# Later steps for the norm and gating tail of each head in the HGRN software pipeline, with the engines' step walks extended to match

A Trainium2 kernel in raw Bass, reviewed for correctness before it was run.

## The reference

~~~python
import jax, jax.numpy as jnp
from jax import lax
import numpy as np
D_MODEL = 1024
BATCH = 1
SEQ = 512
DEPTH = 1
CHUNK = 64
POOL_WIDTH = 1024
POOL_WINDOWS = (2, 4, 8, 16)
POOL_GROUPS = len(POOL_WINDOWS)
POOL_GROUP_WIDTH = POOL_WIDTH // POOL_GROUPS
HGRN_WIDTH = 1024
HGRN_EXPAND = 128
HGRN_HEADS = HGRN_WIDTH // HGRN_EXPAND
HGRN_HEAD_V = HGRN_WIDTH // HGRN_HEADS
MIX_WIDTH = POOL_WIDTH + HGRN_WIDTH
IN_WIDTH = 2 * POOL_WIDTH + 4 * HGRN_WIDTH
EPS = 1e-6
def rms_norm(x, w):
    xf = x.astype(jnp.float32)
    xf = xf * lax.rsqrt(jnp.mean(xf * xf, axis=-1, keepdims=True) + EPS)
    return xf * w.astype(jnp.float32)
def multiscale_pool(u, pool_w, pool_scale):
    B, S, _ = u.shape
    cs = jnp.cumsum(u, axis=1)
    count = jnp.arange(1, S + 1, dtype=jnp.float32)[None, :, None]
    outs = []
    for g, w in enumerate(POOL_WINDOWS):
        lo, hi = g * POOL_GROUP_WIDTH, (g + 1) * POOL_GROUP_WIDTH
        cs_g = cs[..., lo:hi]
        prev = jnp.pad(cs_g, ((0, 0), (w, 0), (0, 0)))[:, :S]
        mean = (cs_g - prev) / jnp.minimum(count, float(w))
        outs.append(mean - u[..., lo:hi])
    d = jnp.stack(outs, axis=2)
    y = jnp.einsum('bsgc,gcd->bsgd', d, pool_w.astype(jnp.float32))
    return y.reshape(B, S, POOL_WIDTH) * pool_scale.astype(jnp.float32)
def _to_chunks(t):
    B, S, H, D = t.shape
    return t.reshape(B, S // CHUNK, CHUNK, H, D).transpose(1, 0, 3, 2, 4)
def hgrn2_chunkwise(q, log_f, k, v):
    B, S, H, dk = q.shape
    dv = v.shape[-1]
    causal = jnp.tril(jnp.ones((CHUNK, CHUNK), dtype=bool))[:, :, None]
    def step(state, xs):
        qc, lfc, kc, vc = xs
        b = jnp.cumsum(lfc, axis=2)
        o_inter = jnp.einsum('bhtk,bhkv->bhtv', qc * jnp.exp(b), state)
        diff = b[:, :, :, None, :] - b[:, :, None, :, :]
        decay = jnp.exp(jnp.where(causal, diff, -jnp.inf))
        attn = jnp.einsum('bhtk,bhsk,bhtsk->bhts', qc, kc, decay)
        o_intra = jnp.einsum('bhts,bhsv->bhtv', attn, vc)
        b_last = b[:, :, -1, :]
        k_dec = kc * jnp.exp(b_last[:, :, None, :] - b)
        new_state = jnp.exp(b_last)[..., None] * state + jnp.einsum('bhsk,bhsv->bhkv', k_dec, vc)
        return new_state, o_inter + o_intra
    state0 = jnp.zeros((B, H, dk, dv), jnp.float32)
    _, o = lax.scan(step, state0, (_to_chunks(q), _to_chunks(log_f), _to_chunks(k), _to_chunks(v)))
    return o.transpose(1, 0, 3, 2, 4).reshape(B, S, H, dv)
def first_inputs(seed: int = 0) -> dict:
    key = jax.random.key(seed)
    ks = jax.random.split(key, 12)
    f32 = jnp.float32
    x = jax.random.normal(ks[0], (BATCH, SEQ, D_MODEL), f32)
    c = jax.random.normal(ks[1], (BATCH, D_MODEL), f32)
    norm_pre_w = 1.0 + 0.05 * jax.random.normal(ks[2], (DEPTH, D_MODEL), f32)
    ada_w = 0.5 * D_MODEL ** -0.5 * jax.random.normal(ks[3], (DEPTH, D_MODEL, 3 * D_MODEL), f32)
    ada_b = 0.01 * jax.random.normal(ks[4], (DEPTH, 3 * D_MODEL), f32)
    w_in = D_MODEL ** -0.5 * jax.random.normal(ks[5], (DEPTH, D_MODEL, IN_WIDTH), f32)
    pool_w = POOL_GROUP_WIDTH ** -0.5 * jax.random.normal(
        ks[6], (DEPTH, POOL_GROUPS, POOL_GROUP_WIDTH, POOL_GROUP_WIDTH), f32)
    pool_scale = 1.0 + 0.05 * jax.random.normal(ks[7], (DEPTH, POOL_WIDTH), f32)
    hgrn_lower_bounds = 0.5 * jax.random.normal(ks[8], (DEPTH, HGRN_WIDTH), f32)
    hgrn_norm_w = 1.0 + 0.05 * jax.random.normal(ks[9], (DEPTH, HGRN_HEAD_V), f32)
    w_out = MIX_WIDTH ** -0.5 * jax.random.normal(ks[10], (DEPTH, MIX_WIDTH, D_MODEL), f32)
    norm_post_w = 1.0 + 0.05 * jax.random.normal(ks[11], (DEPTH, D_MODEL), f32)
    return {"x": x, "c": c, "norm_pre_w": norm_pre_w, "ada_w": ada_w, "ada_b": ada_b,
            "w_in": w_in, "pool_w": pool_w, "pool_scale": pool_scale,
            "hgrn_lower_bounds": hgrn_lower_bounds, "hgrn_norm_w": hgrn_norm_w,
            "w_out": w_out, "norm_post_w": norm_post_w}
def first_block(x, c, norm_pre_w, ada_w, ada_b, w_in, pool_w, pool_scale,
              hgrn_lower_bounds, hgrn_norm_w, w_out, norm_post_w):
    B, S, D = x.shape
    f32 = jnp.float32
    lb_sm = jax.nn.softmax(hgrn_lower_bounds.astype(f32), axis=0)
    lower_bounds = jnp.cumsum(lb_sm, axis=0) - lb_sm[0]
    silu_c = jax.nn.silu(c.astype(f32))
    h_res = x.astype(f32)
    for l in range(DEPTH):
        mod = silu_c @ ada_w[l].astype(f32) + ada_b[l].astype(f32)
        shift, scale, gate = jnp.split(mod[:, None, :], 3, axis=-1)
        h = rms_norm(h_res, norm_pre_w[l]) * (1.0 + scale) + shift
        z = h @ w_in[l].astype(f32)
        u_pool, g_pool, q, f_pre, i_in, g_h = jnp.split(
            z, np.cumsum([POOL_WIDTH, POOL_WIDTH, HGRN_WIDTH, HGRN_WIDTH, HGRN_WIDTH]), axis=-1)
        pool_out = multiscale_pool(u_pool, pool_w[l], pool_scale[l]) * jax.nn.silu(g_pool)
        lb = lower_bounds[l]
        f = lb + (1.0 - lb) * jax.nn.sigmoid(f_pre)
        log_f = jnp.log(f)
        k = 1.0 - f
        heads = lambda t, d: t.reshape(B, S, HGRN_HEADS, d)
        o = hgrn2_chunkwise(heads(q, HGRN_EXPAND), heads(log_f, HGRN_EXPAND),
                            heads(k, HGRN_EXPAND), heads(i_in, HGRN_HEAD_V))
        o = rms_norm(o, hgrn_norm_w[l]) * jax.nn.silu(heads(g_h, HGRN_HEAD_V))
        hgrn_out = o.reshape(B, S, HGRN_WIDTH)
        y = jnp.concatenate([pool_out, hgrn_out], axis=-1) @ w_out[l].astype(f32)
        h_res = h_res + gate * rms_norm(y, norm_post_w[l])
    return h_res.astype(x.dtype)
GRID_W = 64
CTX_LEN = 256
D_MIX = D_MODEL
C_CONV = D_MIX // 2
CONV_K = 31
N_HEADS = 8
QK_NOPE = 64
QK_ROPE = 32
V_DIM = 64
Q_LORA = 384
KV_LORA = 256
D_FF = 2816
FFN_K = 3
Q_BLOCK = 128
ROPE_THETA = 10000.0
LN_EPS = 1e-5
ALPHA = (2 * DEPTH) ** 0.25
BETA = (8 * DEPTH) ** -0.25
D_IN = 2 * C_CONV + Q_LORA + KV_LORA + QK_ROPE
SOFTMAX_SCALE = (QK_NOPE + QK_ROPE) ** -0.5
def layer_norm(x, g=None, b=None):
    xf = x.astype(jnp.float32)
    mu = xf.mean(-1, keepdims=True)
    var = jnp.square(xf - mu).mean(-1, keepdims=True)
    y = (xf - mu) * lax.rsqrt(var + LN_EPS)
    if g is not None:
        y = y * g.astype(jnp.float32) + b.astype(jnp.float32)
    return y.astype(x.dtype)
def rms_norm_2(x, g):
    xf = x.astype(jnp.float32)
    y = xf * lax.rsqrt(jnp.square(xf).mean(-1, keepdims=True) + LN_EPS) * g.astype(jnp.float32)
    return y.astype(x.dtype)
def dwconv(x, w, b):
    k = w.shape[0]
    y = lax.conv_general_dilated(x, w[:, None, :], window_strides=(1,),
                                 padding=[(k // 2, k // 2)],
                                 dimension_numbers=('NWC', 'WIO', 'NWC'),
                                 feature_group_count=x.shape[-1])
    return y + b
def axial_rope_tables(n, dtype):
    rows = n // GRID_W
    row = jnp.repeat(jnp.arange(rows), GRID_W)
    col = jnp.tile(jnp.arange(GRID_W), rows)
    n_freq = QK_ROPE // 4
    inv = ROPE_THETA ** (-jnp.arange(n_freq, dtype=jnp.float32) / n_freq)
    ang = jnp.concatenate([row[:, None] * inv, col[:, None] * inv], axis=-1)
    return jnp.cos(ang).astype(dtype), jnp.sin(ang).astype(dtype)
def apply_rope(x, cos, sin):
    half = x.shape[-1] // 2
    x1, x2 = x[..., :half], x[..., half:]
    return jnp.concatenate([x1 * cos - x2 * sin, x2 * cos + x1 * sin], axis=-1)
def mixer_inputs(h, w_in):
    z = h @ w_in
    return jnp.split(z, [2 * C_CONV, 2 * C_CONV + Q_LORA, 2 * C_CONV + Q_LORA + KV_LORA], axis=-1)
def conformer_conv(u, dw_w, dw_b, ln_g, ln_b):
    a, gte = jnp.split(u, 2, axis=-1)
    v = a * jax.nn.sigmoid(gte)
    v = dwconv(v, dw_w, dw_b)
    return jax.nn.silu(layer_norm(v, ln_g, ln_b))
def mla_queries(cq, q_norm_g, w_uq, cos, sin):
    b, n = cq.shape[:2]
    q = (rms_norm_2(cq, q_norm_g) @ w_uq).reshape(b, n, N_HEADS, QK_NOPE + QK_ROPE)
    q_nope, q_rope = q[..., :QK_NOPE], q[..., QK_NOPE:]
    if cos is not None:
        q_rope = apply_rope(q_rope, cos[:, None, :], sin[:, None, :])
    return q_nope, q_rope
def mla_keys_values(ckv, kr, kv_norm_g, w_ukv, cos, sin):
    b, n = ckv.shape[:2]
    kv = (rms_norm_2(ckv, kv_norm_g) @ w_ukv).reshape(b, n, N_HEADS, QK_NOPE + V_DIM)
    k_nope, v = kv[..., :QK_NOPE], kv[..., QK_NOPE:]
    k_rope = kr if cos is None else apply_rope(kr, cos, sin)
    return k_nope, k_rope, v
def attend(q_nope, q_rope, k_nope, k_rope, v):
    s = (jnp.einsum('bqhd,bkhd->bhqk', q_nope, k_nope)
         + jnp.einsum('bqhr,bkr->bhqk', q_rope, k_rope)).astype(jnp.float32) * SOFTMAX_SCALE
    p = jax.nn.softmax(s, axis=-1).astype(v.dtype)
    return jnp.einsum('bhqk,bkhd->bqhd', p, v)
def attend_blocked(q_nope, q_rope, k_nope, k_rope, v):
    b, n = q_nope.shape[:2]
    nb = n // Q_BLOCK
    qn = q_nope.reshape(b, nb, Q_BLOCK, N_HEADS, QK_NOPE).transpose(1, 0, 2, 3, 4)
    qr = q_rope.reshape(b, nb, Q_BLOCK, N_HEADS, QK_ROPE).transpose(1, 0, 2, 3, 4)
    out = lax.map(lambda qs: attend(qs[0], qs[1], k_nope, k_rope, v), (qn, qr))
    return out.transpose(1, 0, 2, 3, 4).reshape(b, n, N_HEADS, V_DIM)
def merge_groups(conv_out, attn_out, w_o, b_o):
    b, n = conv_out.shape[:2]
    cat = jnp.concatenate([conv_out, attn_out.reshape(b, n, N_HEADS * V_DIM)], axis=-1)
    return cat @ w_o + b_o
def conv_ffn(h, w_up, dw_w, dw_b, w_down, b_down):
    u = dwconv(h @ w_up, dw_w, dw_b)
    g, val = jnp.split(u, 2, axis=-1)
    return (jax.nn.silu(g) * val) @ w_down + b_down
def second_inputs(seed: int = 0) -> dict:
    key = jax.random.key(seed)
    ks = jax.random.split(key, 32)
    L = DEPTH
    def nrm(k, shape, s):
        return s * jax.random.normal(k, shape, jnp.float32)
    return {
        'x': nrm(ks[0], (BATCH, SEQ, D_MODEL), 1.0),
        'c': nrm(ks[1], (BATCH, D_MODEL), 1.0),
        'ctx': nrm(ks[2], (BATCH, CTX_LEN, D_MODEL), 1.0),
        'c_ctx': nrm(ks[3], (D_MODEL,), 1.0),
        'w_ada': nrm(ks[4], (L, D_MODEL, 6 * D_MODEL), D_MODEL ** -0.5),
        'b_ada': nrm(ks[5], (L, 6 * D_MODEL), 0.02),
        'w_in': nrm(ks[6], (L, D_MODEL, D_IN), D_MODEL ** -0.5),
        'conv_dw_w': nrm(ks[7], (L, CONV_K, C_CONV), CONV_K ** -0.5),
        'conv_dw_b': nrm(ks[8], (L, C_CONV), 0.02),
        'conv_ln_g': 1.0 + nrm(ks[9], (L, C_CONV), 0.05),
        'conv_ln_b': nrm(ks[10], (L, C_CONV), 0.02),
        'q_norm_g': 1.0 + nrm(ks[11], (L, Q_LORA), 0.05),
        'w_uq': nrm(ks[12], (L, Q_LORA, N_HEADS * (QK_NOPE + QK_ROPE)), Q_LORA ** -0.5),
        'kv_norm_g': 1.0 + nrm(ks[13], (L, KV_LORA), 0.05),
        'w_ukv': nrm(ks[14], (L, KV_LORA, N_HEADS * (QK_NOPE + V_DIM)), KV_LORA ** -0.5),
        'w_o': nrm(ks[15], (L, D_MIX, D_MODEL), BETA * D_MIX ** -0.5),
        'b_o': nrm(ks[16], (L, D_MODEL), 0.02),
        'ln1_g': 1.0 + nrm(ks[17], (L, D_MODEL), 0.05),
        'ln1_b': nrm(ks[18], (L, D_MODEL), 0.02),
        'w_up': nrm(ks[19], (L, D_MODEL, 2 * D_FF), D_MODEL ** -0.5),
        'ffn_dw_w': nrm(ks[20], (L, FFN_K, 2 * D_FF), FFN_K ** -0.5),
        'ffn_dw_b': nrm(ks[21], (L, 2 * D_FF), 0.02),
        'w_down': nrm(ks[22], (L, D_FF, D_MODEL), BETA * D_FF ** -0.5),
        'b_down': nrm(ks[23], (L, D_MODEL), 0.02),
        'ln2_g': 1.0 + nrm(ks[24], (L, D_MODEL), 0.05),
        'ln2_b': nrm(ks[25], (L, D_MODEL), 0.02),
    }
def second_block(x, c, ctx, c_ctx, w_ada, b_ada, w_in, conv_dw_w, conv_dw_b, conv_ln_g, conv_ln_b,
              q_norm_g, w_uq, kv_norm_g, w_ukv, w_o, b_o, ln1_g, ln1_b,
              w_up, ffn_dw_w, ffn_dw_b, w_down, b_down, ln2_g, ln2_b):
    n = x.shape[1]
    cos, sin = axial_rope_tables(n, x.dtype)
    x = layer_norm(x)
    ctx = layer_norm(ctx)
    for i in range(DEPTH):
        last = i == DEPTH - 1
        mod = jax.nn.silu(c) @ w_ada[i] + b_ada[i]
        sh1, sc1, g1, sh2, sc2, g2 = jnp.split(mod[:, None, :], 6, axis=-1)
        modc = jax.nn.silu(c_ctx) @ w_ada[i] + b_ada[i]
        sh1c, sc1c, g1c, sh2c, sc2c, g2c = jnp.split(modc, 6)
        u_c, cq_c, ckv_c, kr_c = mixer_inputs(ctx * (1 + sc1c) + sh1c, w_in[i])
        k_nope_c, k_rope_c, v_c = mla_keys_values(ckv_c, kr_c, kv_norm_g[i], w_ukv[i], None, None)
        u_l, cq_l, ckv_l, kr_l = mixer_inputs(x * (1 + sc1) + sh1, w_in[i])
        k_nope_l, k_rope_l, v_l = mla_keys_values(ckv_l, kr_l, kv_norm_g[i], w_ukv[i], cos, sin)
        q_nope_l, q_rope_l = mla_queries(cq_l, q_norm_g[i], w_uq[i], cos, sin)
        attn_l = attend_blocked(q_nope_l, q_rope_l,
                                jnp.concatenate([k_nope_c, k_nope_l], axis=1),
                                jnp.concatenate([k_rope_c, k_rope_l], axis=1),
                                jnp.concatenate([v_c, v_l], axis=1))
        conv_l = conformer_conv(u_l, conv_dw_w[i], conv_dw_b[i], conv_ln_g[i], conv_ln_b[i])
        y_l = merge_groups(conv_l, attn_l, w_o[i], b_o[i])
        x_mid = layer_norm(ALPHA * x + g1 * y_l, ln1_g[i], ln1_b[i])
        if not last:
            q_nope_c, q_rope_c = mla_queries(cq_c, q_norm_g[i], w_uq[i], None, None)
            attn_c = attend(q_nope_c, q_rope_c, k_nope_c, k_rope_c, v_c)
            conv_c = conformer_conv(u_c, conv_dw_w[i], conv_dw_b[i], conv_ln_g[i], conv_ln_b[i])
            y_c = merge_groups(conv_c, attn_c, w_o[i], b_o[i])
            ctx = layer_norm(ALPHA * ctx + g1c * y_c, ln1_g[i], ln1_b[i])
            f_c = conv_ffn(ctx * (1 + sc2c) + sh2c, w_up[i], ffn_dw_w[i], ffn_dw_b[i], w_down[i], b_down[i])
            ctx = layer_norm(ALPHA * ctx + g2c * f_c, ln2_g[i], ln2_b[i])
        f_l = conv_ffn(x_mid * (1 + sc2) + sh2, w_up[i], ffn_dw_w[i], ffn_dw_b[i], w_down[i], b_down[i])
        x = layer_norm(ALPHA * x_mid + g2 * f_l, ln2_g[i], ln2_b[i])
    return x
def setup_inputs(seed=0):
    out = dict(first_inputs(seed))
    for name, value in second_inputs(seed + 1).items():
        if name != "x":
            out[name + "_2"] = value
    return out
def reference(
    x, c, norm_pre_w, ada_w, ada_b, w_in, pool_w, pool_scale, hgrn_lower_bounds, hgrn_norm_w,
    w_out, norm_post_w, c_2, ctx_2, c_ctx_2, w_ada_2, b_ada_2, w_in_2, conv_dw_w_2, conv_dw_b_2,
    conv_ln_g_2, conv_ln_b_2, q_norm_g_2, w_uq_2, kv_norm_g_2, w_ukv_2, w_o_2, b_o_2, ln1_g_2,
    ln1_b_2, w_up_2, ffn_dw_w_2, ffn_dw_b_2, w_down_2, b_down_2, ln2_g_2, ln2_b_2,
):
    x = first_block(
        x, c, norm_pre_w, ada_w, ada_b, w_in, pool_w, pool_scale, hgrn_lower_bounds,
        hgrn_norm_w, w_out, norm_post_w,
    )
    return second_block(
        x, c_2, ctx_2, c_ctx_2, w_ada_2, b_ada_2, w_in_2, conv_dw_w_2, conv_dw_b_2, conv_ln_g_2,
        conv_ln_b_2, q_norm_g_2, w_uq_2, kv_norm_g_2, w_ukv_2, w_o_2, b_o_2, ln1_g_2, ln1_b_2,
        w_up_2, ffn_dw_w_2, ffn_dw_b_2, w_down_2, b_down_2, ln2_g_2, ln2_b_2,
    )
_drawn_inputs = setup_inputs
def setup_inputs(seed=0):
    import zlib
    import numpy as np
    out = dict(_drawn_inputs(seed))
    spreads = {}
    factors = {'ada_b': 4.357,
     'pool_scale': 5.366,
     'hgrn_norm_w': 4.186,
     'norm_post_w': 3.524,
     'ctx_2': 7.958,
     'b_ada_2': 3.485,
     'conv_dw_b_2': 8.0,
     'conv_ln_g_2': 7.4,
     'conv_ln_b_2': 40.026,
     'q_norm_g_2': 8.0,
     'kv_norm_g_2': 8.0,
     'b_o_2': 5.389,
     'ln1_b_2': 2.683,
     'ffn_dw_b_2': 8.0,
     'b_down_2': 5.698,
     'ln2_b_2': 2.823}
    for name, (base, spread) in spreads.items():
        noise = np.random.default_rng([zlib.crc32(name.encode()), seed]).standard_normal(out[name].shape)
        drawn = base * np.exp(spread * noise) if base else spread * noise
        out[name] = __import__('jax').numpy.asarray(drawn.astype(out[name].dtype))
    for name, factor in factors.items():
        out[name] = (out[name] * factor).astype(out[name].dtype)
    return out
~~~

## The kernel before

This version passed the check below.

Parts that the change does not touch are left out, as marked.

~~~python
import numpy as np
from contextlib import ExitStack
import concourse.bass as bass
from concourse import mybir
F32 = mybir.dt.float32
F32R = mybir.dt.float32r
U8 = mybir.dt.uint8
ALU = mybir.AluOpType
ACTF = mybir.ActivationFunctionType
AX = mybir.AxisListType
MUL, ADD, SUB = ALU.mult, ALU.add, ALU.subtract
S = 512
D = 1024
EPS1 = 1e-6
EPS2 = 1e-5
ALPHA = 2 ** 0.25
SCALE = 96 ** -0.5
NCTX = 256
NKEY = NCTX + S
PARAMS = [("c", 8), ("norm_pre_w", 8), ("ada_b", 24), ("pool_scale", 8), ("hgrn_lower_bounds", 8),
          ("hgrn_norm_w", 1), ("norm_post_w", 8), ("c_2", 8), ("c_ctx_2", 8), ("conv_dw_b_2", 4),
          ("conv_ln_g_2", 4), ("conv_ln_b_2", 4), ("q_norm_g_2", 3), ("kv_norm_g_2", 2), ("b_o_2", 8),
          ("ln1_g_2", 8), ("ln1_b_2", 8), ("b_ada_2", 48), ("ffn_dw_b_2", 44), ("b_down_2", 8),
          ("ln2_g_2", 8), ("ln2_b_2", 8), ("conv_dw_w_2", 124), ("ffn_dw_w_2", 132)]
NPAR = sum(n for _, n in PARAMS)
# ... lines 26 to 177 left out
LAY = stream_layout()
OFFS, at_ = [], 0
BLOCKS = []
LAST_BLOCK = {}
# ... lines 182 to 192 left out
NRAW, NW = 3, 4
FIRST_ADA = [n for n, it in enumerate(LAY) if it[0] == "a" and it[1][0] == "ada_w" and it[2] < 4]
LATER_ADA = [n for n, it in enumerate(LAY) if it[0] == "a" and n not in FIRST_ADA]
# ... lines 196 to 240 left out
ADA_PLAN = ada_plan()
class Sems:
    def __init__(self, nc, ctx):
        def sem(name):
            return Sem(ctx.enter_context(nc.semaphore(name)))
# ... lines 246 to 271 left out
def build_in(nc, ctx, A, out, consts, masks):
    def sb(name, shape, dt=F32, c=ctx):
        return c.enter_context(nc.sbuf_tensor(name, shape, dt))
    S_ = Sems(nc, ctx)
    EV, AX = (S_.a_ev, S_.v_ev), (S_.a_ax, S_.v_ax, S_.v_s)
    IDN = sb("IDN", [128, 128])
    ONES = sb("ONES", [128, 128])
    NPOW = sb("NPOW", [128, 8])
    PC = sb("PC", [128, NPAR])
    PX = sb("PX", [128, 256])
    SCT = sb("SCT", [128, 64])
    RAW = [sb(f"RAW{i}", [128, 2048]) for i in range(NRAW)]
    WH = [sb(f"WH{i}", [128, 1024], F32R) for i in range(NW)]
    WL = [sb(f"WL{i}", [128, 1024], F32R) for i in range(NW)]
    XL = sb("XL", [128, 8, S])
    DG = sb("DG", [128, 512])
    PTA = sb("PTA", [128, 1536])
    HH = sb("HH", [128, 8, S], F32R)
    HL = sb("HL", [128, 8, S], F32R)
    PB = [ctx.enter_context(nc.psum_tensor(f"PB{i}", [128, 1024], F32)) for i in range(4)]
# ... lines 292 to 306 left out
    LB, LT, OML, BX = newcols(8), newcols(8), newcols(8), newcols(4)
    A1, G1, FS = newcols(8), newcols(8), newcols(44)
    SC1, SC2, SC1C, A2, B2 = newcols(8), newcols(8), newcols(8), newcols(8), newcols(8)
    CST, CNT, NM = newcols(8), newcols(16), newcols(12)
# ... lines 311 to 313 left out
    SM = sb("SM", [128, 512], F32, c1)
    FAC = sb("FAC", [128, 64], F32, c1)
    MK = sb("MK", [128, 7 * 128], U8, c1)
    CC = sb("CC", [128, 24], F32, c1)
    ACC = sb("ACC", [128, 2, 512], F32, c1)
    MPH = sb("MPH", [128, 8, S], F32R, c1)
    MPL = sb("MPL", [128, 8, S], F32R, c1)
    DH = sb("DH", [128, 2, S], F32R, c1)
    DL = sb("DL", [128, 2, S], F32R, c1)
    HB = sb("HB", [128, 10, S], F32, c1)
    GP = sb("GP", [128, 2, S], F32, c1)
    AT = sb("AT", [128, S], F32, c1)
    KDT = sb("KDT", [128, S], F32, c1)
    E0 = sb("E0", [128, S], F32, c1)
    Q0 = sb("Q0", [128, S], F32, c1)
    SS = sb("SS", [128, 7, 128], F32, c1)
    XR = [PTA[:, 512 * i:512 * i + 512] for i in range(3)] + [sb("XR3", [128, S], F32, c1)[:, :]]
    UPA = sb("UPA", [128, 3 * (16 + S)], F32, c1)
    UP = [UPA[:, i * (16 + S):(i + 1) * (16 + S)] for i in range(3)]
    XT = XL
    XT2 = HB[:, 0:8, :]
    MKF = HB[:, 0:2, :].rearrange("p a n -> p (a n)")[:, 0:896]
    MKv = MK[:, :].rearrange("p (l n) -> p l n", n=128)
    GPS = [GP[:, :, :], HB[:, 0:2, :]]
# ... lines 338 to 340 left out
    CH = sb("CH", [128, 6, 512], F32R, c2)
    CL = sb("CL", [128, 6, 512], F32R, c2)
    QG = sb("QG", [128, 4, S], F32, c2)
    KG = sb("KG", [128, 4, NKEY], F32, c2)
    VG = sb("VG", [128, 6, 256], F32, c2)
    KR = sb("KR", [128, NKEY], F32, c2)
    VP = sb("VP", [128, 4, S + 30], F32, c2)
    CV = sb("CV", [128, 4, S], F32, c2)
    OTm = sb("OTm", [128, 4, 512], F32, c2)
    PM = [sb(f"PM{i}", [128, NKEY], F32, c2) for i in range(2)]
    CS = sb("CS", [128, NKEY], F32, c2)
    TMP = sb("TMP", [128, 1024], F32, c2)
    XC = KG[:, :, :].rearrange("p a n -> p (a n)")[:, 0:2048].rearrange("p (k n) -> p k n", n=NCTX)
    HCH = CH[:, 0:4, :].rearrange("p a n -> p (a n)").rearrange("p (k n) -> p k n", n=NCTX)
    HCL = CL[:, 0:4, :].rearrange("p a n -> p (a n)").rearrange("p (k n) -> p k n", n=NCTX)
    CQ = QG[:, 0:3, :]
    CKV = KG[:, 0:2, :]
    CKH, CKL = (z[:, 3:6, :].rearrange("p a n -> p (a n)").rearrange("p (k n) -> p k n", n=NKEY) for z in (CH, CL))
    PT = [PTA[:, 768 * i:768 * i + 768] for i in range(2)]
    csrc = A["ctxT"].rearrange("(k p) t -> p k t", p=128)
    c2.close()
    c3 = ExitStack()
    AH = sb("AH", [128, 22, S], F32R, c3)
    AL = sb("AL", [128, 22, S], F32R, c3)
    YG = [PTA[:, 512 * i:512 * i + 512] for i in range(3)] + [sb("YG3", [128, S], F32, c3)[:, :]]
    c3.close()
    MH, ML = HH, HL
    def raw_of(n):
        return RAW[n % NRAW]
    def js(j):
        return slice(j * 128, (j + 1) * 128)
    def mix_at(kk):
        if 2 <= kk < 10:
            return MPH[:, kk - 2, :], MPL[:, kk - 2, :]
        return HH[:, (kk - 10) % 16, :], HL[:, (kk - 10) % 16, :]
    def head_bufs(h):
        return [HB[:, 5 * (h % 2) + i, :] for i in range(5)]
    EW = XR[0:3] + [u[:, 16:] for u in UP]
    def ew_buf(h, i):
        return EW[(7 * h + i) % 6]
    def ew_before(h, i):
        q = 7 * h + i - 6
        return None if q < 0 else ("kt", q // 7) if q % 7 == 6 else ("sc", q // 7, q % 7 + 1)
    def halves_of(l, *tiles):
        return [z.rearrange("p (n b) -> p n b", b=1 << l) for z in tiles]
    def tap(i, b):
        return col("ffn_dw_w_2", 44 * i + b)
    POOL_TICKS = [32, 33, 34, 35, 36, 37, 40, 41, 42, 43, 46, 47, 48, 49, 52, 53]
    def tick_of(nb, t):
        return 4 * (nb - 4) + t if nb < B_POOL else 112 + 4 * POOL_TICKS.index(nb) + t
    def heads_at(nb, t):
        return [(h, tick_of(nb, t) - 16 * h) for h in range(8) if -3 <= tick_of(nb, t) - 16 * h < 20]
    def sp_prog(e):
        sp = Eng(e)
        def fetch(n):
            if n >= NRAW:
                if LAY[n - NRAW][0] == "w":
                    sp.wait_ge(S_.v_w, LAST_BLOCK[n - NRAW])
                else:
                    sp.wait_ge(S_.v_ada, ("item", n - NRAW))
                    if n - NRAW in FIRST_ADA and LAY[n - NRAW][2] % 2 == 0:
                        sp.wait_ge(S_.p_sm, ("ada", n - NRAW))
            o, size = OFFS[n]
            src = A["wstream"][o:o + 128 * size].rearrange("(p n) -> p n", p=128)
            sp.dma(raw_of(n)[:, 0:size], src).then_inc(S_.raw[n % NRAW], n, by=16)
        for i in range(2):
            sp.dma(XT[:, 4 * i:4 * i + 4, :], xsrc[:, 4 * i:4 * i + 4, :]).then_inc(S_.x[i], "x", by=16)
        item = {b: n for n, b in LAST_BLOCK.items()}
        to_x2, to_ctx = item[57] + 2, item[75] + 1
        for n in range(len(LAY)):
            fetch(n)
            if n == to_x2:
                sp.wait_ge(S_.g_s, ("oh", 7))
                sp.wait_ge(S_.v_h, ("mix", 3))
                for i in range(2):
                    sp.dma(XT2[:, 4 * i:4 * i + 4, :], xsrc[:, 4 * i:4 * i + 4, :]).then_inc(S_.x[2 + i], "x2", by=16)
            if n == to_ctx:
                sp.wait_ge(S_.v_s, ("x1", 7))
                sp.wait_ge(S_.g_s, ("xa", 7))
                sp.wait_ge(S_.p_sm, "d3")
                sp.dma(XC, csrc).then_inc(S_.ctx, "ctx", by=16)
        for k in range(8):
            sp.wait_ge(S_.a_s, ("y", k))
            sp.dma(out[k * 128:(k + 1) * 128, :], XL[:, k, :]).then_inc(S_.out, ("out", k), by=16)
        sp.wait_ge(S_.out, ("out", 7))
    def pool_prog(e):
        g = Eng(e)
        def power(o, i, n, name):
            g.tt(o, i, NPOW[:, 0:n], ALU.pow).then_inc(S_.g_s, name)
        def clear(h):
            if h:
                g.wait_ge(S_.p_sm, ("qs", h - 1))
            g.memset(AT[:, :], 0.0).then_inc(S_.g_s, ("at0", h))
        def ew(h, l):
            half, blk = 1 << (l - 1), 1 << l
            Bb = head_bufs(h)[2]
            x = ew_buf(h, l - 1)
            Bv, Xv = halves_of(l, Bb, x)
            ref = Bv[:, :, half - 1:half].broadcast_to([128, 512 // blk, half])
            g.wait_ge(S_.v_s, ("b", h))
            if ew_before(h, l - 1):
                g.wait_ge(S_.p_sm, ew_before(h, l - 1))
            g.tt(Xv[:, :, half:blk], Bv[:, :, half:blk], ref, SUB)
            g.tt(Xv[:, :, 0:half], ref, Bv[:, :, 0:half], SUB).then_inc(S_.g_s, ("ew", h, l))
        def hgrn(h, step):
            Vb, Kb, Bb, Qb, Gb = head_bufs(h)
            if step == -1:
                clear(h)
            if step < 3:
                ew(h, step + 4)
            elif step == 3:
                x = ew_buf(h, 6)
                Bv, Xv = halves_of(6, Bb, x)
                g.wait_ge(S_.p_sm, ew_before(h, 6))
                g.tt(Xv, Bv[:, :, 63:64].broadcast_to([128, 8, 64]), Bv, SUB).then_inc(S_.g_s, ("kd", h))
            elif step == 14:
                sc = sct(h % 2)
                g.wait_ge(S_.v_ax, ("st", h))
                power(sc[:, 4:8], sc[:, 0:4], 4, ("pow", h))
            elif step == 18:
                g.wait_ge(S_.v_ax, ("dg", h))
                g.wait_ge(S_.a_ev, ("z", h, 3))
                g.tt(XT[:, h, :], XT[:, h, :], Gb, MUL).then_inc(S_.g_s, ("oh", h))
        g.memset(ONES[:, :], 1.0).then_inc(S_.g_s, "ones")
        g.memset(NPOW[:, :], -0.5).then_inc(S_.g_s, "npow")
        g.wait_ge(S_.a_s, ("xsq", 0))
        for k in range(1, 8):
            g.wait_ge(S_.a_s, ("xsq", k))
            if k > 1:
                g.wait_ge(S_.g_s)
            g.tt(Q0[:, :], Q0[:, :], XR[(k - 1) % 4], ADD).then_inc(S_.g_s, ("xs", k))
        g.wait_ge(S_.v_ax, "xs")
        power(sct(2)[:, 4:8], sct(2)[:, 0:4], 4, "xpow")
        g.wait_ge(S_.msk, "m")
        g.cp(MK[:, :], MKF).then_inc(S_.g_s, "mk")
        for u in UP:
            g.memset(u[:, 0:16], 0.0).then_inc(S_.g_s)
        g.wait_ge(S_.a_ax, "xd")
        for k in range(8):
            g.tt(XT[:, k, :], XT[:, k, :], Q0[:, :], MUL).then_inc(S_.g_s, ("xn", k))
        for step in range(-3, 0):
            hgrn(0, step)
        for nb in range(4, 32):
            for t in range(4):
                for h, step in heads_at(nb, t):
                    hgrn(h, step)
        def pool_adds(p, m):
            u, src = UP[0], UP[0]
            was = ("d", p, 0) if m else ("d", p + 1, 1) if p < 3 else None
            g.wait_ge(S_.a_ev, ("u", p, m))
            if was:
                g.wait_ge(S_.v_h, was)
            for i in range(p + 1):
                d, dst = 1 << i, UP[1 + i % 2]
                if i:
                    g.wait_ge(S_.g_s)
                op = g.tt(dst[:, 16:], src[:, 16:], src[:, 16 - d:528 - d], ADD)
                op.then_inc(S_.g_s, ("us", p, m) if i == p else ("us", p, m, i))
                src = dst
        def recur(*blocks):
            for nb in blocks:
                for t in range(4):
                    for h, step in heads_at(nb, t):
                        hgrn(h, step)
        recur(32, 33, 34)
        for p in (3, 2, 1, 0):
            for m in range(2):
                if p == 3 and m == 1:
                    recur(35, 36)
                pool_adds(p, m)
        g.wait_ge(S_.p_sm, ("qs", 7))
        g.wait_ge(S_.v_s, ("ss", 7))
        for kk in range(1, 8):
            g.wait_ge(S_.a_s, ("gy", kk))
            if kk == 1:
                g.tt(AT[:, :], XT[:, 0, :], XT[:, 1, :], ADD).then_inc(S_.g_acc, ("g", kk))
                for i in range(2):
                    g.wait_ge(S_.x[2 + i], "x2")
                g.tt(E0[:, :], XT2[:, 0, :], XT2[:, 1, :], ADD).then_inc(S_.g_acc, ("x", kk))
            elif kk < 7:
                g.wait_ge(S_.g_acc, ("g", kk - 1))
                g.tt(AT[:, :], AT[:, :], XT[:, kk, :], ADD).then_inc(S_.g_acc, ("g", kk))
            if kk > 1:
                g.wait_ge(S_.g_acc, ("x", kk - 1))
                g.tt(E0[:, :], E0[:, :], XT2[:, kk, :], ADD).then_inc(S_.g_acc, ("x", kk))
            if kk < 7:
                g.wait_ge(S_.a_s, ("sq", kk))
                if kk > 1:
                    g.wait_ge(S_.g_acc, ("y", kk - 1))
                g.tt(Q0[:, :], Q0[:, :], XR[(3 * kk - 3) % 4], ADD).then_inc(S_.g_acc, ("y", kk))
        g.wait_ge(S_.v_s, "vy")
        power(FS[:, 4:8], FS[:, 0:4], 4, "ry")
        g.wait_ge(S_.v_s, "ex")
        power(FS[:, 32:36], FS[:, 24:28], 4, "rr")
        g.wait_ge(S_.a_ax, "d1")
        g.wait_ge(S_.v_s, ("xg", 7))
        g.wait_ge(S_.p_sm, "fs")
        for k in range(8):
            op = g.tt(XT2[:, k, :], XT2[:, k, :], E0[:, :], MUL)
            if k % 2:
                op.then_inc(S_.g_s)
                g.wait_ge(S_.a_ax, "d3")
                g.wait_ge(S_.g_s)
                op = g.tt(XT2[:, k, :], XT2[:, k, :], KDT[:, :], ADD)
            op.then_inc(S_.g_s, ("xa", k))
        g.wait_ge(S_.v_s, ("x1", 7))
        g.wait_ge(S_.p_sm, "d3")
        g.wait_ge(S_.g_s)
        g.memset(VP[:, :, 0:15], 0.0)
        g.memset(VP[:, :, S + 15:S + 30], 0.0).then_inc(S_.g_s, "vp")
        CS1, CS2, CSQ = PM[0][:, 0:NCTX], PM[1][:, 0:NCTX], PM[0][:, NCTX:2 * NCTX]
        g.wait_ge(S_.ctx, "ctx")
        g.cp(CS1, XC[:, 0, :]).then_inc(S_.g_acc, ("c1", 0))
        for k in range(1, 8):
            g.wait_ge(S_.a_s, ("cq", k))
            if k > 1:
                g.wait_ge(S_.g_acc, ("c2", k - 1))
            g.tt(CS2, CS2, CSQ, ADD).then_inc(S_.g_acc, ("c2", k))
            g.wait_ge(S_.g_acc, ("c1", k - 1))
            g.tt(CS1, CS1, XC[:, k, :], ADD).then_inc(S_.g_acc, ("c1", k))
# ... lines 561 to 620 left out
    def act_prog(e):
# ... lines 622 to 633 left out
        def hgrn(h, step):
# ... lines 635 to 638 left out
            if step < 3:
                x = ew_buf(h, step + 3)
                a.wait_ge(S_.g_s, ("ew", h, step + 4))
                a.act(x, x, ACTF.Exp).then_inc(S_.a_s, ("ew", h, step + 4))
            elif step == 3:
                a.wait_ge(S_.v_s, ("b", h))
                if h:
# ... lines 646 to 649 left out
                a.act(x, x, ACTF.Exp).then_inc(S_.a_s, ("kd", h))
            elif step == 8:
                a.wait_ge(S_.p_sm, ("kt", h))
                if h:
                    a.wait_ge(S_.p_sm, ("kv", h - 1))
                a.copy(KDT[:, :], aux.of(("kt", h))).then_inc(S_.a_ax, ("kt", h))
            elif step == 13:
                a.wait_ge(S_.p_sm, ("qs", h))
                a.wait_ge(S_.v_h, ("h", 7))
                a.copy(XT[:, h, :], aux.of(("o", h)))
                a.wait_ge(S_.v_s, ("b", min(h + 1, 7)))
                a.act(XR[3], aux.of(("o", h)), ACTF.Square).then_inc(S_.a_ax, ("o", h))
        def recur(nb):
            for t in range(4):
                for h, step in heads_at(nb, t):
                    hgrn(h, step)
        def head(h, b):
# ... lines 667 to 671 left out
            if b == 0:
                a.wait_ge(S_.g_s, "mk")
                a.copy(Vb, z).then_inc(S_.a_ev, ("z", h, b))
            elif b == 1:
                if h > 1:
                    a.wait_ge(S_.v_s, ("kd", h - 2))
# ... lines 678 to 681 left out
                a.act(XR[3], Kb, ACTF.Ln).then_inc(S_.a_s, ("ln", h))
            elif b == 2:
                a.copy(Qb, z).then_inc(S_.a_ev, ("z", h, b))
            else:
# ... lines 686 to 720 left out
            hgrn(0, step)
        for h in range(1, 8):
            for b in range(4):
                recur(4 * h + b)
                after(4 * h + b)
                head(h, b)
        def mix(kk, src, name, gate=None):
            a.wait_ge(*name)
            if gate:
                a.wait_ge(*gate)
            a.copy(mix_at(kk)[0], src).then_inc(S_.a_h, ("mix", kk))
        def tail(p, m):
            a.wait_ge(S_.v_s, ("pd", p, m))
            if p < 3:
                a.wait_ge(S_.p_blk, {2: 39, 1: 45, 0: 51}[p])
            src = UP[1 + p % 2]
            a.copy(DH[:, m, :], src[:, 16:]).then_inc(S_.a_h, ("d", p, m))
        def pool_gate(p, m, nb):
            after(nb)
            if p == 3:
                a.wait_ge(S_.v_s, ("kd", 6))
                a.wait_ge(S_.p_sm, ("qs", 6))
            elif p < 2:
                a.wait_ge(S_.v_h, ("mix", 2 * (p + 2) + 1))
            a.act(GPS[p % 2][:, m, :], main.of(("gp", p, m)), ACTF.Silu).then_inc(S_.a_ev, ("gp", p, m))
        def pool_u(p, m, nb):
            after(nb)
            if m or p < 3:
                was = (p, 0) if m else (p + 1, 1)
                a.wait_ge(S_.v_s, ("pd",) + was)
            else:
                a.wait_ge(S_.p_sm, ("kt", 7))
            a.copy(UP[0][:, 16:], main.of(("u", p, m))).then_inc(S_.a_ev, ("u", p, m))
        def pool_mix(p, m, nb):
            after(nb)
            kk = 2 * p + m
            mix(kk, GPS[p % 2][:, m, :], (S_.v_ev, ("pm", p, m)), None if kk >= 2 else (S_.p_blk, 53))
        for h in range(2):
            mix(8 + h, XT[:, h, :], (S_.g_s, ("oh", h)))
        for m in range(2):
            recur(32 + m)
            pool_gate(3, m, 32 + m)
        for m in range(2):
            recur(34 + m)
            if m:
                tail(3, 0)
            pool_u(3, m, 34 + m)
        for p, nb in ((2, 36), (1, 42), (0, 48)):
            recur(nb)
            pool_gate(p, 0, nb)
            tail(p + 1, 1)
            pool_gate(p, 1, nb + 1)
            for m in range(2):
                pool_mix(p + 1, m, nb + 2 + m)
            pool_u(p, 0, nb + 4)
            tail(p, 0)
            pool_u(p, 1, nb + 5)
        for h in range(2, 8):
            mix(8 + h, XT[:, h, :], (S_.g_s, ("oh", h)), (S_.p_blk, 53))
        for kk in range(8):
            nb = B_OUT if kk == 0 else B_OUT + 2 + 2 * kk
            split(nb + NW)
            if kk == 0:
                tail(0, 1)
                for m in range(2):
                    pool_mix(0, m, nb + 1 + m)
            last = nb + 3 if kk == 0 else nb + 1
            after(last)
            y = main.of(("y", kk))
            gk = G1[:, kk:kk + 1]
            x1, x3 = (XR[(3 * kk - 3) % 4], XR[(3 * kk - 1) % 4]) if kk else (Q0[:, :], GP[:, 0, :])
            a.wait_ge(S_.v_s, "g1")
            a.wait_ge(S_.v_h, ("mix", 8 + kk))
            a.act(XT[:, kk, :], y, ACTF.Identity, scale=gk).then_inc(S_.a_s, ("gy", kk))
            if kk == 0:
                a.wait_ge(S_.v_h, ("mix", 1))
            for i, x in ((0, x1), (2, x3)):
                q = 3 * kk - 3 + i
                if q >= 4:
                    a.wait_ge(S_.g_acc if (q - 4) % 3 == 0 else S_.v_s, ("ygde"[0] if (q - 4) % 3 == 0 else "d" if (q - 4) % 3 == 1 else "e", (q - 4) // 3 + 1))
                if i == 0:
                    a.act(x, y, ACTF.Square).then_inc(S_.a_s, ("sq", kk))
                else:
                    a.act(x, y, ACTF.Square, scale=gk).then_inc(S_.a_ev, ("y", kk))
        a.wait_ge(S_.p_sm, "fs")
        a.wait_ge(S_.p_sm, "d1")
        a.copy(E0[:, :], aux.of("d1")).then_inc(S_.a_ax, "d1")
        a.wait_ge(S_.p_sm, "d3")
        a.copy(KDT[:, :], aux.of("d3")).then_inc(S_.a_ax, "d3")
        for k in range(8):
            x = PTA[:, 768 * (k % 2):768 * (k % 2) + 512]
            a.wait_ge(S_.v_s, ("x1", k))
            if k >= 2:
                a.wait_ge(S_.v_h, ("h2", k - 2))
            a.act(x, XL[:, k, :], ACTF.Identity, bias=M2[:, k:k + 1], scale=SC1[:, k:k + 1]).then_inc(S_.a_s, ("h2", k))
            a.wait_ge(S_.a_s)
            a.copy(MH[:, k, :], x).then_inc(S_.a_h, ("h2", k))
        a.wait_ge(S_.v_s, ("x1", 7))
        a.dma(CS[:, :], consts[:, 704:704 + NKEY]).then_inc(S_.cs, "cs", by=16)
        sides = [(j, k) for j in (2, 3) for k in range(31)]
        def side(n):
            for _ in range(n):
                if sides:
# ... lines 824 to 860 left out
        def squares(src, nm, cols, name, ready):
            SA, SQ = PM[1][:, 0:cols], PM[0][:, 0:cols]
# ... lines 863 to 1041 left out
    def dve_prog(e):
# ... lines 1043 to 1162 left out
        def hgrn(h, step):
# ... lines 1164 to 1166 left out
                Kv, Qv, Xv = halves_of(l, Kb, Qb, ew_buf(h, l - 1))
                v.wait_ge(S_.a_s, ("ew", h, l))
                v.wait_ge(S_.a_ev, ("z", h, 2))
                v.wait_ge(S_.v_s, ("k", h))
                v.tt(Xv[:, :, half:blk], Xv[:, :, half:blk], Qv[:, :, half:blk], MUL)
                v.tt(Xv[:, :, 0:half], Xv[:, :, 0:half], Kv[:, :, 0:half], MUL).then_inc(S_.v_s, ("ew", h, l))
            def sc(l):
                half, blk = (0, 128) if l == 0 else (1 << (l - 1), 1 << l)
                o, d = (z.rearrange("p (j n b) -> p j n b", n=128 // blk, b=blk)[:, :, :, half:blk]
                        for z in (AT[:, :], aux.of(("sc", h, l))))
                m = MKv[:, l, :].rearrange("p (j n b) -> p j n b", j=1, b=blk)[:, :, :, half:blk]\
                    .broadcast_to([128, 4, 128 // blk, blk - half])
                v.wait_ge(S_.p_sm, ("sc", h, l))
                if l == 0:
                    v.wait_ge(S_.g_s, ("at0", h))
                    v.wait_ge(S_.g_s, "mk")
                else:
                    v.wait_ge(S_.v_ax, ("sc", h, l - 1))
                v.where(o, m, d).then_inc(S_.v_ax, ("sc", h, l))
            if step < 3:
                ew(step + 4)
            if 1 <= step < 8:
                sc(step - 1)
            if step == 3:
                v.wait_ge(S_.a_s, ("e0", h))
                if h:
                    v.wait_ge(S_.p_sm, ("qs", h - 1))
                else:
                    v.wait_ge(S_.g_s, ("xn", 7))
                v.tt(Q0[:, :], E0[:, :], Qb, MUL).then_inc(S_.v_s, ("q0", h))
                x = ew_buf(h, 6)
                v.wait_ge(S_.a_s, ("kd", h))
                v.tt(x, x, Kb, MUL).then_inc(S_.v_s, ("kd", h))
            elif step == 10:
                v.wait_ge(S_.p_sm, ("kv", h))
                if h:
                    v.wait_ge(S_.p_sm, ("qs", h - 1))
                for c in range(7):
                    kv = aux.of((f"kv{c % 2}", h))[:, (c // 2) * 128:(c // 2) * 128 + 128]
                    if c == 0:
                        op = v.cp(SS[:, 0, :], kv)
                    else:
                        v.wait_ge(S_.v_s)
                        op = v.stt(SS[:, c, :], SS[:, c - 1, :], E0[:, 64 * c + 63:64 * c + 64], kv, MUL, ADD)
                    op.then_inc(S_.v_s, *[("ss", h), ("kv0", h), ("kv1", h)] * (c == 6))
            elif step == 14:
                v.wait_ge(S_.p_sm, ("st", h))
                if h > 1:
                    v.wait_ge(S_.p_sm, ("dg", h - 2))
                v.ts(sct(h % 2)[:, 0:4], aux.of(("st", h))[:, 0:4], 1.0 / 128, EPS1, MUL, ADD)\
                    .then_inc(S_.v_ax, ("st", h))
            elif step == 16:
                v.wait_ge(S_.g_s, ("pow", h))
                v.wait_ge(S_.p_sm, ("dg", h - 1) if h else "xd")
                diag(DG, sct(h % 2)[:, 4:8], 4, ("dg", h))
            elif step == 18:
                v.wait_ge(S_.p_sm, ("dg", h))
                v.wait_ge(S_.a_ax, ("o", h))
                v.stt(XT[:, h, :], XT[:, h, :], col("hgrn_norm_w"), aux.of(("dg", h)), MUL, MUL)\
                    .then_inc(S_.v_ax, ("dg", h))
        for b in range(4):
            split(b + NW)
        for b in range(4):
            head(0, b)
        for step in range(-3, 0):
            hgrn(0, step)
        for h in range(1, 8):
            for b in range(4):
                nb = 4 * h + b
                for t in range(4):
                    ada(nb, t)
                    for h2, step in heads_at(nb, t):
                        hgrn(h2, step)
                after(nb)
                head(h, b)
        def mix_low(kk, src):
            lo(mix_at(kk)[1], src, mix_at(kk)[0], ("mix", kk), ("mix", kk))
        def tail(p, m):
            src, wd = UP[1 + p % 2], 2 << p
            v.wait_ge(S_.g_s, ("us", p, m))
            v.tt(src[:, 16:16 + wd], src[:, 16:16 + wd], FAC[:, 16 * p:16 * p + wd], MUL).then_inc(S_.v_s)
            v.wait_ge(S_.v_s)
            v.stt(src[:, 16:], src[:, 16:], 1.0 / wd, UP[0][:, 16:], MUL, SUB).then_inc(S_.v_s, ("pd", p, m))
            lo(DL[:, m, :], src[:, 16:], DH[:, m, :], ("d", p, m), ("d", p, m))
        def pool_mix(p, m, nb):
            after(nb)
            kk = 2 * p + m
            x = GPS[p % 2][:, m, :]
            v.wait_ge(S_.a_ev, ("gp", p, m))
            v.stt(x, main.of(("pm", p, m)), col("pool_scale", kk), x, MUL, MUL).then_inc(S_.v_ev, ("pm", p, m))
            mix_low(kk, x)
        def with_ada(nb):
            for t in range(4):
                ada(nb, t)
                for h, step in heads_at(nb, t) if nb < B_OUT else ():
                    hgrn(h, step)
        for h in range(2):
            mix_low(8 + h, XT[:, h, :])
        for nb in range(32, 36):
            with_ada(nb)
            if nb == 35:
                tail(3, 0)
            split(nb + NW)
        for p, nb in ((2, 36), (1, 42), (0, 48)):
            with_ada(nb)
            split(nb + NW)
            tail(p + 1, 1)
# ... lines 1274 to 1428 left out
        def rms(nm, cols, name):
            SA, SQ = PM[1][:, 0:cols], PM[0][:, 0:cols]
# ... lines 1431 to 1654 left out
    def pe_prog(e):
# ... lines 1656 to 1675 left out
        def tiles(bk, nb, xh, xl, ks, nk, tick=None, first=True, last=True, ready=None, sem=None, w=128, part=None,
# ... lines 1677 to 1679 left out
            for i, k in enumerate(order or range(nk)):
# ... lines 1681 to 1684 left out
                if i == nk - 1:
                    if part is None:
                        op.then_inc(S_.p_blk, nb)
                    elif part:
                        op.then_inc(S_.p_sm, part)
                if tick and k in ks:
# ... lines 1691 to 1696 left out
        TK = (1, 3, 5, 7)
# ... lines 1698 to 1751 left out
            for b in range(4):
                first_tile(b, k)
        def hgrn(h, step):
            Vb, Kb, Bb, Qb, Gb = head_bufs(h)
            def sc(l):
                bk = take_aux(("sc", h, l))
                if l == 0:
                    pe.wait_ge(S_.v_s, ("k", h))
                    pe.wait_ge(S_.a_ev, ("z", h, 2))
                else:
                    pe.wait_ge(S_.v_s, ("ew", h, l))
                x = ew_buf(h, l - 1)
                for j in range(4):
                    op = pe.mm(bk[:, js(j)], (Kb if l == 0 else x)[:, js(j)], (Qb if l == 0 else x)[:, js(j)], True, True)
                op.then_inc(S_.p_sm, ("sc", h, l))
            if step == 0:
                bk = take_aux(("vt", h))
                pe.wait_ge(S_.a_ev, ("z", h, 0))
                for j in range(4):
                    op = pe.tr(bk[:, js(j)], Vb[:, js(j)], IDN[:, :])
                op.then_inc(S_.p_sm, ("vt", h))
            if 0 <= step < 7:
                sc(step)
            if step == 7:
                    bk, x = take_aux(("kt", h)), ew_buf(h, 6)
                    pe.wait_ge(S_.v_s, ("kd", h))
                    for j in range(4):
                        op = pe.tr(bk[:, js(j)], x[:, js(j)], IDN[:, :])
                    op.then_inc(S_.p_sm, ("kt", h))
            elif step == 9:
                bk = take_aux(("o", h))
                pe.wait_ge(S_.a_ax, ("vt", h))
                pe.wait_ge(S_.v_ax, ("sc", h, 6))
                for j in range(4):
                    pe.mm(bk[:, js(j)], Vb[:, js(j)], AT[:, js(j)], j == 0, False, True)
                kv = [take_aux((f"kv{i}", h)) for i in range(2)]
                pe.wait_ge(S_.a_ax, ("kt", h))
                for c in range(7):
                    rs = slice((c % 2) * 64, (c % 2) * 64 + 64)
                    op = pe.mm(kv[c % 2][:, js(c // 2)], KDT[rs, js(c // 2)], Vb[rs, js(c // 2)], True, True)
                op.then_inc(S_.p_sm, ("kv", h))
            elif step == 12:
                bk = aux.of(("o", h))
                pe.wait_ge(S_.v_s, ("ss", h))
                for c in range(1, 8):
                    op = pe.mm(bk[:, c * 64:c * 64 + 64], SS[:, c - 1, :], Q0[:, c * 64:c * 64 + 64], False, c == 7, True)
                op.then_inc(S_.p_sm, ("qs", h))
            elif step == 14:
                bk = take_aux(("st", h))
                pe.wait_ge(S_.a_ax, ("o", h))
                sums(bk, XR[3], 4, 0).then_inc(S_.p_sm, ("st", h))
            elif step == 17:
                spread(("dg", h), DG, 4, ("dg", h))
        for h in range(1, 8):
            for b in range(4):
                nb = 4 * h + b
                def tick(t):
                    ada(nb, t)
                    for h2, step in heads_at(nb, t):
                        hgrn(h2, step)
                tiles(take(("z", h, b)), nb, hh, hl, TK, 8, tick)
        def pool_mix(p, m, nb):
            tiles(take(("pm", p, m)), nb, lambda k: DH[:, k, :], lambda k: DL[:, k, :], (), 2,
                  ready=lambda k: ("d", p, k))
        def pool_tiles(name, nb):
            def tick(t):
                ada(nb, t)
                for h, step in heads_at(nb, t):
                    hgrn(h, step)
            tiles(take(name), nb, hh, hl, TK, 8, tick)
        for m in range(2):
            pool_tiles(("gp", 3, m), 32 + m)
        for m in range(2):
            pool_tiles(("u", 3, m), 34 + m)
        for p, nb in ((2, 36), (1, 42), (0, 48)):
            for m in range(2):
                pool_tiles(("gp", p, m), nb + m)
            for m in range(2):
                pool_mix(p + 1, m, nb + 2 + m)
            for m in range(2):
                pool_tiles(("u", p, m), nb + 4 + m)
        for kk in range(8):
            nb = B_OUT if kk == 0 else B_OUT + 2 + 2 * kk
            last = nb + 3 if kk == 0 else nb + 1
            bk = take(("y", kk))
            tiles(bk, nb, lambda k: MPH[:, k, :], lambda k: MPL[:, k, :], TK, 8, lambda t: ada(nb, t), last=False,
                  ready=lambda k: ("mix", k + 2))
            if kk == 0:
                for m in range(2):
                    pool_mix(0, m, nb + 1 + m)
            tiles(bk, last, hh, hl, TK, 8, lambda t: ada(last, t), first=False,
                  ready=lambda k: ("mix", (10 + k) % 16))
        ada(None, None)
        bk = take_aux("fs")
        for i, (c, src, sem, name) in enumerate((
                (2, E0, S_.g_acc, ("x", 7)), (0, Q0, S_.g_acc, ("y", 6)), (1, AT, S_.g_acc, ("g", 6)),
                (3, KDT, S_.v_s, ("d", 6)), (4, GP[:, 0, :], S_.v_s, ("e", 6)),
                (0, XR[18 % 4], S_.a_s, ("sq", 7)), (1, XT[:, 7, :], S_.a_s, ("gy", 7)),
                (3, XR[19 % 4], S_.v_s, ("xg", 7)), (4, XR[20 % 4], S_.a_ev, ("y", 7)))):
            pe.wait_ge(sem, name)
            op = sums(bk, src, 4, 4 * c, i == 0, c == 4, True)
        op.then_inc(S_.p_sm, "fs")
        spread("d1", DG, 4, "d1")
# ... lines 1855 to 2091 left out
def kernel(**inputs):
# ... lines 2093 to 2100 left out
    for name, a in list(packed.items()) + [("consts", con), ("masks", mk)]:
        a = _np.ascontiguousarray(a)
        arrays[f"in_{name}"] = a
        args[name] = nc.dram_tensor(f"in_{name}", a.shape, _mybir.dt.from_np(a.dtype), kind="ExternalInput").ap()
    out = nc.dram_tensor("out_0", (D, S), _mybir.dt.float32, kind="ExternalOutput").ap()
# ... lines 2106 to 2109 left out
~~~

## The change

The last part of each head's recurrence is a chain that crosses engines: power on Pool, diagonal on DVE, spread on PE, scaling on DVE, gating on Pool. The change spaces that chain out, moving the diagonal from step 16 to 18, the spread from 17 to 20, the scaling from 18 to 21 and the gate product from 18 to 22, so that each engine finds its input ready and does not stall. The step window grows from 20 to 23. Pool and ACT also walk block 37, where the last head's new steps fall.

~~~diff
--- before.py
+++ after.py
@@ -388,9 +388,9 @@
     POOL_TICKS = [32, 33, 34, 35, 36, 37, 40, 41, 42, 43, 46, 47, 48, 49, 52, 53]
     def tick_of(nb, t):
         return 4 * (nb - 4) + t if nb < B_POOL else 112 + 4 * POOL_TICKS.index(nb) + t
     def heads_at(nb, t):
-        return [(h, tick_of(nb, t) - 16 * h) for h in range(8) if -3 <= tick_of(nb, t) - 16 * h < 20]
+        return [(h, tick_of(nb, t) - 16 * h) for h in range(8) if -3 <= tick_of(nb, t) - 16 * h < 23]
     def sp_prog(e):
         sp = Eng(e)
         def fetch(n):
             if n >= NRAW:
@@ -456,9 +456,9 @@
             elif step == 14:
                 sc = sct(h % 2)
                 g.wait_ge(S_.v_ax, ("st", h))
                 power(sc[:, 4:8], sc[:, 0:4], 4, ("pow", h))
-            elif step == 18:
+            elif step == 22:
                 g.wait_ge(S_.v_ax, ("dg", h))
                 g.wait_ge(S_.a_ev, ("z", h, 3))
                 g.tt(XT[:, h, :], XT[:, h, :], Gb, MUL).then_inc(S_.g_s, ("oh", h))
         g.memset(ONES[:, :], 1.0).then_inc(S_.g_s, "ones")
@@ -505,9 +505,9 @@
         recur(32, 33, 34)
         for p in (3, 2, 1, 0):
             for m in range(2):
                 if p == 3 and m == 1:
-                    recur(35, 36)
+                    recur(35, 36, 37)
                 pool_adds(p, m)
         g.wait_ge(S_.p_sm, ("qs", 7))
         g.wait_ge(S_.v_s, ("ss", 7))
         for kk in range(1, 8):
@@ -768,8 +768,9 @@
         for p, nb in ((2, 36), (1, 42), (0, 48)):
             recur(nb)
             pool_gate(p, 0, nb)
             tail(p + 1, 1)
+            recur(nb + 1)
             pool_gate(p, 1, nb + 1)
             for m in range(2):
                 pool_mix(p + 1, m, nb + 2 + m)
             pool_u(p, 0, nb + 4)
@@ -1214,13 +1215,13 @@
                 if h > 1:
                     v.wait_ge(S_.p_sm, ("dg", h - 2))
                 v.ts(sct(h % 2)[:, 0:4], aux.of(("st", h))[:, 0:4], 1.0 / 128, EPS1, MUL, ADD)\
                     .then_inc(S_.v_ax, ("st", h))
-            elif step == 16:
+            elif step == 18:
                 v.wait_ge(S_.g_s, ("pow", h))
                 v.wait_ge(S_.p_sm, ("dg", h - 1) if h else "xd")
                 diag(DG, sct(h % 2)[:, 4:8], 4, ("dg", h))
-            elif step == 18:
+            elif step == 21:
                 v.wait_ge(S_.p_sm, ("dg", h))
                 v.wait_ge(S_.a_ax, ("o", h))
                 v.stt(XT[:, h, :], XT[:, h, :], col("hgrn_norm_w"), aux.of(("dg", h)), MUL, MUL)\
                     .then_inc(S_.v_ax, ("dg", h))
@@ -1799,9 +1800,9 @@
             elif step == 14:
                 bk = take_aux(("st", h))
                 pe.wait_ge(S_.a_ax, ("o", h))
                 sums(bk, XR[3], 4, 0).then_inc(S_.p_sm, ("st", h))
-            elif step == 17:
+            elif step == 20:
                 spread(("dg", h), DG, 4, ("dg", h))
         for h in range(1, 8):
             for b in range(4):
                 nb = 4 * h + b
~~~

## The check

The check is the build for the chip, then a run in the instruction-level simulator with its race detector on. The run must end, and the outputs must be finite and agree with the reference within bounds. The ways it can end:

A. it passes
B. a data race: two accesses to the same memory (SBUF, PSUM or DRAM) that nothing orders, a PSUM bank conflict among them
C. a semaphore race: a wait that different increments can meet, or an increment or clear that is not ordered with a wait and can change what the wait sees
D. deadlock or hang: instructions wait on each other for ever, whether the build finds the cycle, the simulator stops, or the run times out
E. NaN or inf turns up in an output or on the way
F. wrong values: finite, but they differ from the reference by more than the check allows
G. a read of memory that was never written or still holds another tile's data, or an access out of bounds
H. the build refuses the kernel: no space, an operand or instruction that the hardware rules do not allow, or a check of the builder such as low-precision accumulation
I. the chip stops the program with an error

## The review, before the run

**Where the new steps land.** The main blocks give `4 * (nb - 4) + t`. From block 32 on the tick is `112 + 4 * POOL_TICKS.index(nb) + t`. Head 7 starts at tick 112, so block 36 (index 4) holds its steps 16 to 19 and block 37 (index 5) holds steps 20 to 23, of which the window keeps 20, 21 and 22. Before the change, head 7's last active step was 18, in block 36. Now the diagonal (18) is in block 36. The spread (20), the scaling (21) and the gate product (22) are in block 37.

**Who walks block 37, and when.** This is the place that deserves the least trust.
- PE walks it in `pool_tiles(("gp", p, m), nb + m)`, with p=2 and m=1. Nothing seen there depends on the pool tail.
- Pool now runs `recur(35, 36, 37)` before `pool_adds(3, 1)`. At block 37, t=2, `hgrn(7, 22)` executes `g.wait_ge(S_.v_ax, ("dg", h))` with h=7. Only afterwards does Pool reach `pool_adds(3, 1)`, which raises `("us", 3, 1)`.
- DVE raises `v_ax ("dg", 7)` at step 21, which is block 37, t=1. Its loop for p=2 begins `with_ada(nb)`, `split(nb + NW)`, `tail(p + 1, 1)` with nb=36. Block 37 can only come after that tail, in the lines left out, because everything earlier walks blocks up to 36.
- DVE's `tail(3, 1)` opens with `v.wait_ge(S_.g_s, ("us", p, m))`, which is `("us", 3, 1)`.

So Pool waits in `hgrn(7, 22)` for DVE's step 21. DVE stands in `tail(3, 1)` waiting for Pool's `pool_adds(3, 1)`, which sits behind that same Pool wait. Both streams run in order, so neither side can move. In the old version step 18 was inside DVE's `with_ada(36)`, ahead of the tail, and Pool's `recur(35, 36)` could finish.

The change touches no DVE ordering line. ACT's new `recur(nb + 1)` does not help: the visible ACT steps end at 13, and ACT's own `tail(3, 1)` waits on `("pd", 3, 1)`, which DVE never produces. If the omitted DVE lines did not walk block 37 at all, the increment for `("dg", 7)` would not exist, which is no better.

**Heads 0 to 6.** Their step 22 is at tick 16h+22, at most 118, which is block 33. All engines reach it before the pool tails, so the order is spread 20, scale 21, gate 22. No cycle appears there.

**DG.** The diagonal of h waits `p_sm ("dg", h - 1)`, and the spread of h-1 is at tick 16h+4. Safe.

**Statistics columns.** `sct(h % 2)` is rewritten at step 14 of h+2 behind `p_sm ("dg", h)`, so the later diagonal read is still covered.

**XT.** DVE scales it after `a_ax ("o", h)`, Pool multiplies after `v_ax ("dg", h)`, and ACT's mix copies wait on `("oh", h)`. Ordered.

**Gate buffer.** Pool now reads `Gb` in block 4h+9. Head h+2 overwrites it after block 4h+11. The guard is in omitted ACT lines. The distance shrinks but the order of the walks stays right.

**XT2 over HB.** The reload waits on `("oh", 7)`, so it follows the later gate product.

**Auxiliary PSUM banks.** `("dg", h)` is now taken beside the next head's scoring at step 4 and is read one tick later. Only a few takes lie between, and `take_aux` is unchanged. A plausible but small risk of a bank conflict.

**Numerics, shapes, dtypes.** The instructions and operands are identical; only their places move.

Chances: A 3%, B 2%, C 1%, D 91%, E 0.5%, F 0.5%, G 0.5%, H 1%, I 0.5%.

Forecast: D

## The result

The version deadlocked.

~~~text
DeadlockException: Deadlock detected!
simulate(): machine quiescent with 18 timeline(s) still parked — deadlock:
  core 0 I-1409: parked on SemWait { wait: SyncWait { sync_type: semaphore, id: 125, ant_name: Some("v_s"), wait_mode: sem_ge_imm, wait_value: Some(174), wait_reg: None }, receive_overhead_ns: 8 }
  core 0 I-1411: parked on DeviceAcquire { device: Engine { engine: Activation, component: WAIT_STAGE }, role: OTHER, parts: DeviceParts { mask: 65535, mode: 0 } }
  core 0 I-1412: parked on DeviceAcquire { device: Engine { engine: Activation, component: WAIT_STAGE }, role: OTHER, parts: DeviceParts { mask: 65535, mode: 0 } }
  core 0 I-1414: parked on DeviceAcquire { device: Engine { engine: Activation, component: WAIT_STAGE }, role: OTHER, parts: DeviceParts { mask: 65535, mode: 0 } }
  core 0 I-152: parked on SemWait { wait: SyncWait { sync_type: semaphore, id: 116, ant_name: Some("v_w"), wait_mode: sem_ge_imm, wait_value: Some(42), wait_reg: None }, receive_overhead_ns: 0 }
  core 0 I-4264: parked on DeviceAcquire { device: Engine { engine: PE, component: WAIT_STAGE }, role: OTHER, parts: DeviceParts { mask: 65535, mode: 0 } }
  core 0 I-4264: parked on SemWait { wait: SyncWait { sync_type: semaphore, id: 122, ant_name: Some("v_h"), wait_mode: sem_ge_imm, wait_value: Some(12), wait_reg: None }, receive_overhead_ns: 29 }
  core 0 I-4265: parked on DeviceAcquire { device: Engine { engine: PE, component: WAIT_STAGE }, role: OTHER, parts: DeviceParts { mask: 65535, mode: 0 } }
  core 0 I-4266: parked on DeviceAcquire { device: Engine { engine: PE, component: WAIT_STAGE }, role: OTHER, parts: DeviceParts { mask: 65535, mode: 0 } }
  core 0 I-4268: parked on DeviceAcquire { device: Engine { engine: PE, component: WAIT_STAGE }, role: OTHER, parts: DeviceParts { mask: 65535, mode: 0 } }
  core 0 I-560: parked on SemWait { wait: SyncWait { sync_type: semaphore, id: 120, ant_name: Some("v_ax"), wait_mode: sem_ge_imm, wait_value: Some(89), wait_reg: None }, receive_overhead_ns: 35 }
  core 0 I-562: parked on DeviceAcquire { device: Engine { engine: Pool, component: WAIT_STAGE }, role: OTHER, parts: DeviceParts { mask: 65535, mode: 0 } }
  core 0 I-9460: parked on SemWait { wait: SyncWait { sync_type: semaphore, id: 126, ant_name: Some("g_s"), wait_mode: sem_ge_imm, wait_value: Some(110), wait_reg: None }, receive_overhead_ns: 7 }
  core 0 I-9462: parked on DeviceAcquire { device: Engine { engine: DVE, component: WAIT_STAGE }, role: OTHER, parts: DeviceParts { mask: 65535, mode: 0 } }
[cut]
~~~

## The repair

A later version passed the same check. Against the failing version:

~~~diff
--- before.py
+++ after.py
@@ -500,19 +500,21 @@
         def recur(*blocks):
             for nb in blocks:
                 for t in range(4):
                     for h, step in heads_at(nb, t):
                         hgrn(h, step)
         recur(32, 33, 34)
         for p in (3, 2, 1, 0):
             for m in range(2):
                 if p == 3 and m == 1:
-                    recur(35, 36, 37)
+                    recur(35, 36)
+                if p == 2 and m == 0:
+                    recur(37)
                 pool_adds(p, m)
         g.wait_ge(S_.p_sm, ("qs", 7))
         g.wait_ge(S_.v_s, ("ss", 7))
         for kk in range(1, 8):
             g.wait_ge(S_.a_s, ("gy", kk))
             if kk == 1:
                 g.tt(AT[:, :], XT[:, 0, :], XT[:, 1, :], ADD).then_inc(S_.g_acc, ("g", kk))
                 for i in range(2):
                     g.wait_ge(S_.x[2 + i], "x2")
~~~

## Why

**The lines.** Two edits meet. The gate product of each head moves to `elif step == 22:` in Pool's program, and the DVE scaling that feeds it moves to `elif step == 21:`. For head 7, whose step 0 is tick 112, both now fall in block 37. Pool's walk then becomes `recur(35, 36, 37)`, placed before `pool_adds(3, 1)`. DVE's order is not changed.

**Code order on both sides.**
- Pool: `pool_adds(3, 0)`, then blocks 35, 36 and 37, then `pool_adds(3, 1)`. In block 37 it meets `g.wait_ge(S_.v_ax, ("dg", h))` with h = 7. The increment `("us", 3, 1)` comes after that wait.
- DVE: `with_ada(36)`, `split(40)`, `tail(3, 1)`. The tail opens with `v.wait_ge(S_.g_s, ("us", p, m))`. Block 37, which holds step 21 and so `("dg", 7)`, comes after the tail.

So Pool waits for an increment that lies behind DVE's wait, and DVE waits for one that lies behind Pool's wait. Before the change the scaling was at step 18, in block 36, ahead of the DVE tail, and no circle existed.

**The numbers in the message.** DVE is parked on `g_s` at 110, and Pool's increments can be counted.

| Increments on `g_s` | Count |
|---|---|
| ones, npow | 2 |
| `("xs", k)` | 7 |
| xpow, mk | 2 |
| `UP` memsets | 3 |
| `("xn", k)` | 8 |
| per head: one `at0`, six `ew`, one `kd`, one `pow`, one `oh`; eight heads | 80 |
| `pool_adds(3, 0)` | 4 |
| `pool_adds(3, 1)` | 4 |
| total | 110 |

Thus 110 is `("us", 3, 1)`, with `("oh", 7)` counted before it.

Pool is parked on `v_ax` at 89, which fits `("dg", 7)`. Some of the increments of `v_ax` are in lines left out, so that value cannot be counted.

The others follow. ACT's wait on `v_s` fits `("pd", 3, 1)` in its own `tail(3, 1)`. PE's wait on `v_h` at 12 fits `("d", 3, 1)`: eight for `h`, two for `mix`, then the two `d`. SP's wait on `v_w` at 42 fits the split of block 41, one past `split(40)`, if each split counts one. These last three are readings, not proofs.

**The repair.** `recur(35, 36)` restores the old walk before `pool_adds(3, 1)`, and `recur(37)` now runs just before `pool_adds(2, 0)`. Pool raises `("us", 3, 1)` first, DVE leaves its tail, walks block 37 and raises `("dg", 7)`, and Pool's wait is met. No wait was removed; the new place in Pool's order cures the circle. Both edits are needed: without the second, Pool would never run head 7's gate product.

The repair leaves ACT's `recur(nb + 1)` and all the new step numbers in place, so neither is a fault by itself. It also leaves DVE alone and passes, so the omitted DVE lines do raise `("dg", 7)` after the tail.

## On a chip

It would hang a chip as well: the queues of VectorE and GpSimd are strict FIFO according to the Trainium skill's PSUM page, so neither wait can be passed over. The page on debugging hangs in the Trainium skill names an unsatisfiable set of semaphore waits as a usual cause of a hang. No run on a chip is shown.

## The review in hindsight

The review was right in letter and cause. The step that decided it was mapping head 7's ticks to blocks and then writing down, engine by engine, what each does before block 37. It put Pool's `hgrn(7, 22)` ahead of `pool_adds(3, 1)`, and DVE's `tail(3, 1)` ahead of block 37. The wait value 110 on `g_s` confirms the DVE side to the count.

It handled the omitted DVE lines well: it argued that block 37 could only come after the tail, and that never walking it would be no better. The passing repair shows the first case holds. Its remark that ACT's added walk does not help also fits, since the version that had it deadlocked.

The open doubt about the auxiliary banks is closed, as far as this check sees, by the later version, which keeps the new step numbers and passes. No real flaw appears in the review.

## What to carry to other kernels

When a step of a software pipeline moves to a later slot, list for every engine the code that stands before and after that slot, not only the slot number. Two engines can walk the same block and still place it on opposite sides of another exchange between them, and then each waits for an increment behind the other's wait. Check above all the last trip, where the steady loop ends and hand-ordered code begins: here heads 0 to 6 were safe and only head 7's scaling moved past a pool tail on DVE. Where one engine raises a semaphore in order, counting its increments up to the parked wait value then names the awaited increment.
